# A change to a kernel

A Trainium2 kernel in Tile. Each change is traced through the code before it is run; then its result is given, and at the end why.

## The inputs

From the reference program:

~~~python
D_MODEL = 2048
BATCH = 1
SEQ = 256
DEPTH = 2
CHUNK = 64
N_META = 16
Q_BLOCK = 128
N_MIXERS = 2
RMS_EPS = 1e-6
DA_HEADS = 8
DA_HEAD_DIM = D_MODEL // (2 * DA_HEADS)
DA_V_DIM = 2 * DA_HEAD_DIM
ROPE_THETA = 500000.0
ROPE_DIM = DA_HEAD_DIM // 4
POOL_WINDOWS = (2, 4, 8, 16)
POOL_GROUPS = len(POOL_WINDOWS)
POOL_GROUP_DIM = D_MODEL // POOL_GROUPS
N_ATTN_LAYERS = (DEPTH + 1) // 2
N_POOL_LAYERS = DEPTH // 2
kernel_name = "hybrid_diffattn_pool_streaming_trunk"
_drawn_inputs = setup_inputs
def setup_inputs(seed: int = 0) -> dict:
    key = jax.random.key(seed)
    ks = jax.random.split(key, 16)
    D = D_MODEL
    f = jnp.float32
    nrm = jax.random.normal
    return {
        "x": nrm(ks[0], (BATCH, SEQ, D), f),
        "meta_tokens": nrm(ks[1], (N_META, D), f),
        "pre_norm_g": 1.0 + 0.05 * nrm(ks[2], (DEPTH, D), f),
        "post_norm_g": 1.0 + 0.05 * nrm(ks[3], (DEPTH, D), f),
        "attn_w_in": nrm(ks[4], (N_ATTN_LAYERS, D, 4 * D), f) * D ** -0.5,
        "attn_w_out": nrm(ks[5], (N_ATTN_LAYERS, D, D), f) * D ** -0.5,
        "attn_lambda_q1": 0.1 * nrm(ks[6], (N_ATTN_LAYERS, DA_HEAD_DIM), f),
        "attn_lambda_k1": 0.1 * nrm(ks[7], (N_ATTN_LAYERS, DA_HEAD_DIM), f),
        "attn_lambda_q2": 0.1 * nrm(ks[8], (N_ATTN_LAYERS, DA_HEAD_DIM), f),
        "attn_lambda_k2": 0.1 * nrm(ks[9], (N_ATTN_LAYERS, DA_HEAD_DIM), f),
        "attn_subln_g": 1.0 + 0.05 * nrm(ks[10], (N_ATTN_LAYERS, DA_V_DIM), f),
        "pool_w_in": nrm(ks[11], (N_POOL_LAYERS, D, 2 * D), f) * D ** -0.5,
        "pool_w_group": nrm(ks[12], (N_POOL_LAYERS, POOL_GROUPS, POOL_GROUP_DIM, POOL_GROUP_DIM), f) * POOL_GROUP_DIM ** -0.5,
        "pool_scale": 1.0 + 0.1 * nrm(ks[13], (N_POOL_LAYERS, D), f),
        "pool_w_out": nrm(ks[14], (N_POOL_LAYERS, D, D), f) * D ** -0.5,
    }
def setup_inputs(seed=0):
    import zlib
    import numpy as np
    out = dict(_drawn_inputs(seed))
    spreads = {}
    factors = {}
    for name, (base, spread) in spreads.items():
        noise = np.random.default_rng([zlib.crc32(name.encode()), seed]).standard_normal(out[name].shape)
        drawn = base * np.exp(spread * noise) if base else spread * noise
        out[name] = __import__('jax').numpy.asarray(drawn.astype(out[name].dtype))
    for name, factor in factors.items():
        out[name] = (out[name] * factor).astype(out[name].dtype)
    return out
~~~

## The kernel

This version passes the check below.

~~~python
import math
from contextlib import ExitStack
import numpy as np
import concourse.bass as bass
import concourse.tile as tile
from concourse import mybir
from concourse._compat import with_exitstack
F32 = mybir.dt.float32
F32R = mybir.dt.float32r
AF = mybir.ActivationFunctionType
ALU = mybir.AluOpType
AX = mybir.AxisListType
P = 128
D = 2048
KT = D // P
SEQ = 256
NMETA = 16
L = SEQ + NMETA
CHUNK = 64
NH = 8
DH = 128
ROPE = 32
THETA = 500000.0
EPS = 1e-6
WINDOWS = (2, 4, 8, 16)
LAM_INIT = 0.8 - 0.6 * math.exp(-0.3 * 0)
SCALE = DH ** -0.5
MASKED = -3.0e38
CW = 2048
TOK = ((0, 16), (16, 144), (144, 272))
WIN = (0, 16, 144)
C_PRE0, C_PRE1, C_POST0, C_SCALE, C_SUB, C_LAM, C_END = 0, 16, 32, 48, 64, 66, 70
@with_exitstack
def trunk(ctx: ExitStack, tc: tile.TileContext, hT, small, gpost1, rope, w_in, w_out, p_in, p_grp, p_out, out):
    nc = tc.nc
    dve, act, pool, pe = nc.vector, nc.scalar, nc.gpsimd, nc.tensor
    const = ctx.enter_context(tc.tile_pool(name="const", bufs=1))
    wpool = ctx.enter_context(tc.tile_pool(name="wpool", bufs=3))
    base = ctx.enter_context(tc.tile_pool(name="base", bufs=1))
    psum = ctx.enter_context(tc.tile_pool(name="psum", bufs=8, space=bass.MemoryType.PSUM))
    def bank(name):
        return psum.tile([P, 512], F32, tag="bank", name=name)
    chunks = []
    for h in range(NH):
        for t in (2 * h, 2 * h + 1, 16 + 2 * h, 17 + 2 * h, 32 + 2 * h, 33 + 2 * h):
            chunks.append(w_in[t])
    chunks += [w_in[48 + t] for t in range(KT)]
    chunks += [w_out[t] for t in range(KT)]
    order1 = []
    for t in range(KT):
        order1.append(("u", t))
        if t in (7, 10, 14):
            order1.append(("m", (7, 10, 14).index(t)))
    order1 += [("g", 0), ("m", 3)] + [("g", t) for t in range(1, KT)]
    for kind, t in order1:
        chunks.append(p_in[t] if kind == "u" else p_in[16 + t] if kind == "g" else p_grp[t])
    chunks += [p_out[t] for t in range(KT)]
    NCH = len(chunks)
    raw, halves = {}, {}
    def load(i, parts=1):
        if i >= NCH or i in raw:
            return
        t = wpool.tile([P, CW], F32, tag="raw", name=f"raw{i}", bufs=2)
        w = CW // parts
        for q in range(parts):
            nc.sync.dma_start(t[:, q * w:(q + 1) * w], chunks[i][:, q * w:(q + 1) * w])
        raw[i] = t
    def split(i, parts=1, lo=None, dst=None):
        if i >= NCH or i in halves:
            return
        load(i, parts)
        if dst is None:
            hi = wpool.tile([P, CW], F32R, tag="hi", name=f"hi{i}")
            lw = wpool.tile([P, CW], F32R, tag="lo", name=f"lo{i}")
        else:
            hi, lw = dst
        w = CW // parts
        for q in range(parts):
            s = slice(q * w, (q + 1) * w)
            act.copy(hi[:, s], raw[i][:, s])
            (lo or dve).tensor_tensor(out=lw[:, s], in0=raw[i][:, s], in1=hi.bitcast(F32)[:, s], op=ALU.subtract)
        halves[i] = (hi, lw)
    cur = [0]
    def fold(f, o):
        n = KT * L // 2
        while n >= L:
            dve.tensor_tensor(out=o if n == L else f[:, 0:n], in0=f[:, 0:n], in1=f[:, n:2 * n], op=ALU.add)
            n //= 2
    def take(ahead=True):
        i = cur[0]
        cur[0] += 1
        split(i)
        if ahead:
            split(i + 1)
            load(i + 2)
        return halves[i]
    def mm3(o, wh, wl, xh, xl, first, last):
        pe.matmul(o, wh, xh, start=first, stop=False)
        pe.matmul(o, wh, xl, start=False, stop=False)
        pe.matmul(o, wl, xh, start=False, stop=last)
    def busy(n):
        ps = bank("busy")
        for _ in range(n):
            pe.matmul(ps[:, 0:P], ones, ones, start=True, stop=True)
    sp = const.tile([P, C_END], F32, name="sp")
    nc.sync.dma_start(sp, small)
    rp = const.tile([P, 2, L], F32, name="rp")
    ident = const.tile([P, P], F32, name="ident")
    pool.memset(ident, 0.0)
    pool.affine_select(out=ident, in_=ident, pattern=[[-1, P]], compare_op=ALU.not_equal, fill=1.0,
                       base=0, channel_multiplier=1)
    ones = const.tile([P, P], F32, name="ones")
    pool.memset(ones, 1.0)
    warm = const.tile([P, 1], F32, name="warm")
    act.square(warm, ones[:, 0:1])
    ones_r = const.tile([P, P], F32R, name="ones_r")
    pool.tensor_copy(ones_r, ones)
    mhalf = const.tile([P, 3], F32, name="mhalf")
    pool.memset(mhalf, -0.5)
    rcol0 = const.tile([P, 3], F32, name="rcol0")
    lamc = const.tile([P, 1], F32, name="lamc")
    class Norm:
        def __init__(self, sq, name, r=None, more=None):
            self.pb = bank(f"rms_{name}")
            v = self.mean(sq, name, EPS)
            if more is not None:
                v = self.mean(more, name + "b", v)
            self.r = r if r is not None else const.tile([P, 3], F32, tag="nr", name=f"r_{name}")
            pool.tensor_tensor(out=self.r, in0=v, in1=mhalf, op=ALU.pow)
        def mean(self, sq, name, plus):
            c = 505 if isinstance(plus, float) else 508
            for j in range(3):
                self.last = pe.matmul(self.pb[:, c + j:c + j + 1], sq[:, WIN[j]:WIN[j] + P], ones[:, 0:1], start=True, stop=True)
            v = const.tile([P, 3], F32, tag="nv", name=f"v_{name}", bufs=2)
            if isinstance(plus, float):
                dve.tensor_scalar(out=v, in0=self.pb[:, c:c + 3], scalar1=1.0 / D, scalar2=plus, op0=ALU.mult, op1=ALU.add)
            else:
                dve.scalar_tensor_tensor(out=v, in0=self.pb[:, c:c + 3], scalar=1.0 / D, in1=plus, op0=ALU.mult, op1=ALU.add)
            return v
        def spread(self):
            for j, (a, b) in enumerate(TOK):
                pe.matmul(self.pb[:, a:b], self.r[:, j:j + 1].broadcast_to([P, P]), ident[:, 0:b - a], start=True, stop=True)
            return self.pb[:, 0:L]
    r0 = const.tile([P, L], F32, name="r0")
    xh = base.tile([P, KT, L], F32R, tag="xh", name="xh")
    xl = base.tile([P, KT, L], F32R, tag="xl", name="xl")
    oh = base.tile([P, KT, L], F32R, tag="oh", name="oh")
    ol = base.tile([P, KT, L], F32R, tag="ol", name="ol")
    on = base.tile([P, KT, L], F32, tag="big", name="on")
    busy(9)
    x0 = ExitStack()
    xp = x0.enter_context(tc.tile_pool(name="xp", bufs=1))
    xr = xp.tile([P, KT, L], F32, name="xr")
    raw01 = xp.tile([P, 2, CW], F32, name="raw01")
    sq0 = const.tile([P, L], F32, tag="sq", name="sq0")
    XC = (1, 1, 2, 4, 4, 2, 2)
    w01 = w_in.rearrange("c p f -> p c f")
    raw2 = wpool.tile([P, CW], F32, tag="raw", name="raw2", bufs=2)
    raw[0], raw[1], raw[2] = raw01[:, 0, :], raw01[:, 1, :], raw2
    a = 0
    for g, n in enumerate(XC):
        nc.sync.dma_start(xr[:, a:a + n, :], hT[:, a:a + n, :])
        nc.sync.dma_start(raw01[:, :, a * P:(a + n) * P], w01[:, 0:2, a * P:(a + n) * P])
        a += n
        if 2 <= g < 6:
            q = slice((g - 2) * 512, (g - 1) * 512)
            nc.sync.dma_start(raw2[:, q], chunks[2][:, q])
    load(3, 2)
    nc.sync.dma_start(rp, rope)
    for i in range(3):
        halves[i] = (wpool.tile([P, CW], F32R, tag="hi", name=f"hi{i}"), wpool.tile([P, CW], F32R, tag="lo", name=f"lo{i}"))
    acc0 = [bank(f"pq{i}") for i in range(5)]
    def split_part(i, s, lo):
        hi, lw = halves[i]
        act.copy(hi[:, s], raw[i][:, s])
        lo.tensor_tensor(out=lw[:, s], in0=raw[i][:, s], in1=hi.bitcast(F32)[:, s], op=ALU.subtract)
    def run_part(i, a, n):
        for k in range(a, a + n):
            mm3(acc0[i][:, 0:L], halves[i][0][:, k * P:(k + 1) * P], halves[i][1][:, k * P:(k + 1) * P],
                xh[:, k, :], xl[:, k, :], k == 0, k == KT - 1)
    a = 0
    for gi, n in enumerate(XC):
        s = slice(a * P, (a + n) * P)
        for k in range(a, a + n):
            g = sp[:, C_PRE0 + k:C_PRE0 + k + 1]
            t = act.activation(xh[:, k, :], xr[:, k, :], AF.Copy, scale=g)
            dve.scalar_tensor_tensor(out=xl[:, k, :], in0=xr[:, k, :], scalar=g, in1=xh.bitcast(F32)[:, k, :],
                                     op0=ALU.mult, op1=ALU.subtract)
            if k == a:
                split_part(0, s, dve)
                split_part(1, s, pool if gi else dve)
        for i in range(2):
            run_part(i, a, n)
        if gi >= 3:
            split_part(2, slice((gi - 3) * 512, (gi - 2) * 512), dve)
            run_part(2, 4 * (gi - 3), 4)
        a += n
    with tc.issue_after(t.ins):
        split(3, 4)
    xf = xr.rearrange("p k t -> p (k t)")
    for q in range(4):
        s = slice(4 * q * L, 4 * (q + 1) * L)
        with tc.issue_after(t.ins):
            act.square(xf[:, s], xf[:, s])
    run_part(3, 0, KT)
    split(4)
    fold(xf, sq0)
    load(5)
    load(6)
    split(5)
    run_part(4, 0, KT // 2)
    norm0 = Norm(sq0, "pre0", rcol0)
    run_part(4, KT // 2, KT // 2)
    split(6, lo=pool)
    dve.tensor_copy(r0, norm0.spread())
    dve.tensor_tensor(out=rp[:, 0, :], in0=rp[:, 0, :], in1=r0, op=ALU.mult)
    dve.tensor_tensor(out=rp[0:ROPE, 1, :], in0=rp[0:ROPE, 1, :], in1=r0[0:ROPE, :], op=ALU.mult)
    x0.close()
    l0 = ExitStack()
    att = l0.enter_context(tc.tile_pool(name="att", bufs=1))
    ssb = att.tile([P, NH, L], F32, name="ssb")
    lp = const.tile([P, 2], F32, name="lp")
    dve.tensor_tensor(out=lp, in0=sp[:, C_LAM:C_LAM + 2], in1=sp[:, C_LAM + 2:C_LAM + 4], op=ALU.mult)
    psl = bank("psl")
    pe.matmul(psl[:, 0:2], ones, lp, start=True, stop=True)
    le = const.tile([P, 2], F32, name="le")
    act.activation(le, psl[:, 0:2], AF.Exp)
    dve.scalar_tensor_tensor(out=lamc, in0=le[:, 0:1], scalar=LAM_INIT, in1=le[:, 1:2], op0=ALU.add, op1=ALU.subtract)
    sub = const.tile([P, 2], F32, name="sub")
    dve.tensor_scalar(out=sub, in0=sp[:, C_SUB:C_SUB + 2], scalar1=1.0 - LAM_INIT, scalar2=None, op0=ALU.mult)
    def proj(ps, n0, n1, rh, rl):
        wh, wl = take()
        for k in range(KT):
            mm3(ps[:, 0:n1 - n0], wh[:, k * P:(k + 1) * P], wl[:, k * P:(k + 1) * P],
                rh[:, k, n0:n1], rl[:, k, n0:n1], k == 0, k == KT - 1)
    SWAP = [(i + ROPE // 2) % ROPE for i in range(ROPE)]
    class Head:
        pass
    def qk_evac(hd, i, ps):
        dve.tensor_tensor(out=hd.qk[:, i, :], in0=ps[:, 0:L], in1=rp[:, 0, :], op=ALU.mult)
        dve.stream_shuffle(hd.sw[:, i, :], ps[0:ROPE, 0:L], SWAP)
    def qk_split(hd, s):
        dve.tensor_tensor(out=hd.sw[:, s, :], in0=hd.sw[:, s, :],
                          in1=rp[0:ROPE, 1:2, :].broadcast_to([ROPE, 2, L]), op=ALU.mult)
        dve.tensor_tensor(out=hd.qk[0:ROPE, s, :], in0=hd.qk[0:ROPE, s, :], in1=hd.sw[:, s, :], op=ALU.add)
        act.copy(hd.qkh[:, s, :], hd.qk[:, s, :])
        dve.tensor_tensor(out=hd.qkl[:, s, :], in0=hd.qk[:, s, :], in1=hd.qkh.bitcast(F32)[:, s, :], op=ALU.subtract)
    def v_evac(hd, j, ps):
        act.copy(hd.vT[:, j, :], ps[:, 0:L])
    vA = att.tile([96, 256], F32R, name="vA")
    tA = att.tile([96, L], F32R, name="tA")
    pool.memset(vA.bitcast(F32), 0.0)
    pool.memset(tA.bitcast(F32), 0.0)
    def v_turn(hd):
        pA, pB = bank(f"vA{hd.h}"), bank(f"vB{hd.h}")
        for j in range(2):
            pe.transpose(pB[:, j * P:(j + 1) * P], hd.vT[:, j, 16:144], ident)
            pe.transpose(pB[:, 256 + j * P:256 + (j + 1) * P], hd.vT[:, j, 144:272], ident)
            pe.transpose(pA[:, j * P:(j + 1) * P], hd.vT[:, j, 0:P], ident)
        hd.vh = att.tile([P, 2, 256], F32R, name=f"vh{hd.h}", tag="vh")
        hd.vl = att.tile([P, 2, 256], F32R, name=f"vl{hd.h}", tag="vl")
        for j in range(2):
            r = rcol0[:, j + 1:j + 2]
            act.activation(hd.vh[:, j, :], pB[:, 256 * j:256 * j + 256], AF.Copy, scale=r)
            dve.scalar_tensor_tensor(out=hd.vl[:, j, :], in0=pB[:, 256 * j:256 * j + 256], scalar=r,
                                     in1=hd.vh.bitcast(F32)[:, j, :], op0=ALU.mult, op1=ALU.subtract)
        r = rcol0[0:NMETA, 0:1]
        for o in (0, 32):
            act.activation(vA[o:o + NMETA, :], pA[0:NMETA, 0:256], AF.Copy, scale=r)
        dve.scalar_tensor_tensor(out=vA[64:64 + NMETA, :], in0=pA[0:NMETA, 0:256], scalar=r,
                                 in1=vA.bitcast(F32)[0:NMETA, :], op0=ALU.mult, op1=ALU.subtract)
    def scores(hd):
        h = hd.h
        hd.a = []
        for b, (q0, q1) in enumerate(TOK):
            nk, nq = q1, q1 - q0
            if b == 0:
                ps = bank(f"s{h}_0")
                pe.matmul(ps[:, 0:64], hd.qm.rearrange("p m t k -> p (m t k)"),
                          hd.qs[:, :, 2:4, 0:NMETA].rearrange("p t m k -> p m t k"), start=True, stop=True)
                s0 = att.tile([NMETA, 2, NMETA], F32, name=f"s0_{h}", tag="s0")
                for m in range(2):
                    c, r = 32 * m, 64 * m
                    dve.tensor_copy(s0[:, m, :], ps[r:r + NMETA, c:c + NMETA])
                    dve.tensor_tensor(out=s0[:, m, :], in0=s0[:, m, :], in1=ps[r:r + NMETA, c + NMETA:c + 2 * NMETA], op=ALU.add)
                    dve.tensor_tensor(out=s0[:, m, :], in0=s0[:, m, :], in1=ps[r + 32:r + 32 + NMETA, c:c + NMETA], op=ALU.add)
                S = [s0[:, m, :] for m in range(2)]
            else:
                pss = [bank(f"s{h}_{b}_{m}") for m in range(2)] if b == 2 else [bank(f"s{h}_{b}")] * 2
                off = [0, 0 if b == 2 else 256]
                S = []
                for m in range(2):
                    o = pss[m][:, off[m]:off[m] + nk]
                    qs, ks = slice(q0, q0 + P), slice(0, nk)
                    pe.matmul(o, hd.qkh[:, m, qs], hd.qkh[:, 2 + m, ks], start=True, stop=False)
                    pe.matmul(o, hd.qkh[:, m, qs], hd.qkl[:, 2 + m, ks], start=False, stop=False)
                    pe.matmul(o, hd.qkl[:, m, qs], hd.qkh[:, 2 + m, ks], start=False, stop=True)
                    S.append(o)
            mx = att.tile([P, 2], F32, name=f"mx{h}_{b}", tag=f"mx{b}")
            if b == 0:
                dve.reduce_max(mx[0:nq, :], s0, axis=AX.X)
            elif b == 2:
                for m in range(2):
                    dve.memset(pss[m][0:CHUNK, nk - CHUNK:nk], MASKED)
                    dve.reduce_max(mx[:, m:m + 1], S[m], axis=AX.X)
            else:
                two = pss[0].rearrange("p (m k) -> p m k", m=2)
                dve.memset(two[0:CHUNK, :, nk - CHUNK:nk], MASKED)
                dve.reduce_max(mx[0:nq, :], two[0:nq, :, 0:nk], axis=AX.X)
            dve.tensor_scalar(out=mx[0:nq, :], in0=mx[0:nq, :], scalar1=-SCALE, scalar2=None, op0=ALU.mult)
            e = att.tile([P, 2, nk], F32, name=f"e{h}_{b}", tag=f"e{b}")
            z = att.tile([P, 2], F32, name=f"z{h}_{b}", tag=f"z{b}")
            for m in range(2):
                act.activation(e[0:nq, m, :], S[m], AF.Exp, bias=mx[0:nq, m:m + 1], scale=SCALE, accum_out=z[0:nq, m:m + 1])
            dve.reciprocal(z[0:nq, :], z[0:nq, :])
            dve.tensor_tensor(out=z[0:nq, 1:2], in0=z[0:nq, 1:2], in1=lamc[0:nq, :], op=ALU.mult)
            act.activation(e[0:nq, 1, :], e[0:nq, 1, :], AF.Copy, scale=z[0:nq, 1:2])
            A = att.tile([P, max(nk, P)], F32, name=f"a{h}_{b}", tag=f"a{b}")
            dve.scalar_tensor_tensor(out=A[0:nq, 0:nk], in0=e[0:nq, 0, :], scalar=z[0:nq, 0:1], in1=e[0:nq, 1, :],
                                     op0=ALU.mult, op1=ALU.subtract)
            hd.a.append(A)
    def a_turn(hd):
        h = hd.h
        pA, pB = bank(f"aA{h}"), bank(f"aB{h}")
        pe.transpose(pB[:, 256:384], hd.a[2][:, 144:272], ident)
        pe.transpose(pB[:, 0:128], hd.a[1][:, 16:144], ident)
        pe.transpose(pB[:, 128:256], hd.a[2][:, 16:144], ident)
        pe.transpose(pA[0:NMETA, 0:16], hd.a[0][0:NMETA, 0:NMETA], ident[0:NMETA, 0:NMETA])
        pe.transpose(pA[:, 16:144], hd.a[1][:, 0:P], ident)
        pe.transpose(pA[:, 144:272], hd.a[2][:, 0:P], ident)
        hd.th = att.tile([P, 384], F32R, name=f"th{h}", tag="th")
        hd.tl = att.tile([P, 384], F32R, name=f"tl{h}", tag="tl")
        act.copy(hd.th, pB[:, 0:384])
        dve.tensor_tensor(out=hd.tl, in0=pB[:, 0:384], in1=hd.th.bitcast(F32), op=ALU.subtract)
        for o in (0, 64):
            act.copy(tA[o:o + NMETA, :], pA[0:NMETA, 0:L])
        dve.tensor_tensor(out=tA[32:32 + NMETA, :], in0=pA[0:NMETA, 0:L], in1=tA.bitcast(F32)[0:NMETA, :], op=ALU.subtract)
    def values(hd):
        h = hd.h
        hd.sq = att.tile([P, 2, L], F32, name=f"sq{h}", tag="e2")
        for j in range(2):
            s = slice(j * P, (j + 1) * P)
            po = bank(f"o{h}_{j}")
            pe.matmul(po[:, 0:L], vA[:, s], tA, start=True, stop=False)
            mm3(po[:, 16:272], hd.vh[:, 0, s], hd.vl[:, 0, s], hd.th[:, 0:256], hd.tl[:, 0:256], False, False)
            mm3(po[:, 144:272], hd.vh[:, 1, s], hd.vl[:, 1, s], hd.th[:, 256:384], hd.tl[:, 256:384], False, True)
            act.square(hd.sq[:, j, :], po[:, 0:L])
            act.activation(on[:, 2 * h + j, :], po[:, 0:L], AF.Copy, scale=sub[:, j:j + 1])
        dve.tensor_tensor(out=hd.sq[:, 0, :], in0=hd.sq[:, 0, :], in1=hd.sq[:, 1, :], op=ALU.add)
        hd.sh = att.tile([P, 2, L], F32R, name=f"sh{h}", tag="sh")
        act.copy(hd.sh[:, 0, :], hd.sq[:, 0, :])
        dve.tensor_tensor(out=hd.sh[:, 1, :], in0=hd.sq[:, 0, :], in1=hd.sh.bitcast(F32)[:, 0, :], op=ALU.subtract)
    def sums(hd):
        ps = bank(f"sn{hd.h}")
        pe.matmul(ps[:, 0:L], ones_r, hd.sh[:, 0, :], start=True, stop=False)
        pe.matmul(ps[:, 0:L], ones_r, hd.sh[:, 1, :], start=False, stop=True)
        dve.tensor_scalar(out=ssb[:, hd.h, :], in0=ps[:, 0:L], scalar1=1.0 / (2 * DH), scalar2=EPS, op0=ALU.mult, op1=ALU.add)
    def silu_gate(g):
        hd = heads[g // 2]
        ps = bank(f"pg{g}")
        proj(ps, 0, L, xh, xl)
        gs = att.tile([P, L], F32, name=f"gs{g}", tag="gs", bufs=2)
        dve.tensor_tensor(out=gs, in0=ps[:, 0:L], in1=r0, op=ALU.mult)
        act.activation(gs, gs, AF.Silu)
        return gs
    def gate(g, gs):
        dve.tensor_tensor(out=on[:, g, :], in0=on[:, g, :], in1=ssb[:, g // 2, :], op=ALU.mult)
        dve.tensor_tensor(out=on[:, g, :], in0=on[:, g, :], in1=gs, op=ALU.mult)
        act.copy(oh[:, g, :], on[:, g, :])
        dve.tensor_tensor(out=ol[:, g, :], in0=on[:, g, :], in1=oh.bitcast(F32)[:, g, :], op=ALU.subtract)
    heads = [Head() for _ in range(NH)]
    cur[0] = 5
    split(7, lo=pool)
    gates = {}
    for slot in range(NH * 6 + KT):
        if slot < NH * 6:
            h, i = divmod(slot, 6)
            hd = heads[h]
            if i == 0:
                hd.h = h
                hd.qk = att.tile([P, 4, L], F32, name=f"qk{h}", tag="qk")
                hd.qs = att.tile([P, 2, 4, L], F32R, name=f"qs{h}", tag="qs")
                hd.qkh, hd.qkl = hd.qs[:, 0], hd.qs[:, 1]
                hd.qm = att.tile([P, 2, 2, 32], F32R, name=f"qm{h}", tag="qm")
                hd.sw = att.tile([ROPE, 4, L], F32, name=f"sw{h}", tag="sw")
                hd.vT = att.tile([P, 2, L], F32, name=f"vT{h}", tag="vT")
            if slot < 5:
                ps = acc0[slot]
            else:
                ps = bank(f"pq{slot}")
                proj(ps, 0, L, xh, xl)
            if slot == 7:
                scores(heads[0])
                v_turn(heads[0])
            if i < 4:
                qk_evac(hd, i, ps)
                if i % 2:
                    qk_split(hd, slice(i - 1, i + 1))
                if i == 1:
                    pool.tensor_copy(hd.qm, hd.qs[:, :, 0:2, 0:32].rearrange("p t m k -> p m t k"))
            else:
                v_evac(hd, i - 4, ps)
        else:
            g = slot - NH * 6
            gates[g] = silu_gate(g)
        ph, pi = divmod(slot - 6, 6)
        if ph == 0:
            pi = pi - 1 if pi > 1 else -1
        if 0 <= ph < NH:
            hd = heads[ph]
            if pi == 0:
                scores(hd)
                v_turn(hd)
            elif pi == 2:
                a_turn(hd)
            elif pi == 3:
                values(hd)
            elif pi == 4:
                sums(hd)
                if ph >= NH - 2:
                    s = ssb[:, 0:NH - 1, :] if ph == NH - 2 else ssb[:, NH - 1:NH, :]
                    act.activation(s.rearrange("p h t -> p (h t)"), s.rearrange("p h t -> p (h t)"), AF.Sqrt)
        q = slot - (NH * 6 - 1)
        if 0 <= q < NH:
            dve.reciprocal(ssb[:, q, :], ssb[:, q, :])
        if slot >= NH * 6:
            gate(slot - NH * 6, gates.pop(slot - NH * 6))
    l0.close()
    yg = base.tile([P, KT, L], F32, tag="big", name="yg")
    l1 = ctx.enter_context(tc.tile_pool(name="l1", bufs=1))
    h1 = l1.tile([P, KT, L], F32, tag="h1", name="h1")
    for q in range(4):
        nc.sync.dma_start(h1[:, 4 * q:4 * q + 4, :], hT[:, 4 * q:4 * q + 4, :])
    gp1 = l1.tile([P, D], F32, name="gp1")
    nc.sync.dma_start(gp1, gpost1.broadcast_to([P, D]))
    sqy = const.tile([P, L], F32, tag="sq", name="sqy")
    sqz = const.tile([P, L], F32, name="sqz")
    NS = 3
    IU = cur[0] + KT
    for m in range(KT):
        ps = bank(f"py{m}")
        proj(ps, 0, L, oh, ol)
        t = sqy if m == 0 else sqz if m == KT - 1 else l1.tile([P, L], F32, tag="tmp", name=f"sqy{m}", bufs=2)
        act.square(t, ps[:, 0:L])
        if 0 < m < KT - 1:
            pool.tensor_tensor(out=sqy, in0=sqy, in1=t, op=ALU.add)
        act.activation(yg[:, m, :], ps[:, 0:L], AF.Copy, scale=sp[:, C_POST0 + m:C_POST0 + m + 1])
        if m >= KT - 5:
            if m == KT - 5:
                ht = l1.tile([P, 2, CW], F32R, tag="ht", name="w_spare")
                split(IU, dst=(ht[:, 0, :], ht[:, 1, :]))
            elif m >= KT - 3:
                split(IU + m - KT + 3)
                load(IU + m - KT + 4)
                load(IU + m - KT + 5)
    hh = base.tile([P, KT, L], F32R, tag="xh", name="hh")
    hl = base.tile([P, KT, L], F32R, tag="xl", name="hl")
    r1 = l1.tile([P, L], F32, name="r1")
    def un0(t):
        return NMETA - WINDOWS[t // 4]
    i0 = cur[0]
    cur[0] += NS
    load(i0 + NS)
    load(i0 + NS + 1)
    norm = Norm(sqy, "post0", more=sqz)
    with tc.issue_after(norm.last.ins):
        busy(5)
    pr = norm.spread()
    busy(9)
    act.copy(r0, pr)
    accu = [bank(f"pu{t}") for t in range(NS)]
    for k in range(KT):
        if k < 2:
            dve.tensor_tensor(out=yg[:, k, :], in0=yg[:, k, :], in1=pr, op=ALU.mult)
        else:
            pool.tensor_tensor(out=yg[:, k, :], in0=yg[:, k, :], in1=r0, op=ALU.mult)
        dve.tensor_tensor(out=h1[:, k, :], in0=h1[:, k, :], in1=yg[:, k, :], op=ALU.add)
        g = sp[:, C_PRE1 + k:C_PRE1 + k + 1]
        t = act.activation(hh[:, k, :], h1[:, k, :], AF.Copy, scale=g)
        if k == 4:
            gate3 = t
        dve.scalar_tensor_tensor(out=hl[:, k, :], in0=h1[:, k, :], scalar=g, in1=hh.bitcast(F32)[:, k, :],
                                 op0=ALU.mult, op1=ALU.subtract)
        for t in range(NS):
            w, n0 = halves[i0 + t], un0(t)
            mm3(accu[t][:, 0:L - n0], w[0][:, k * P:(k + 1) * P], w[1][:, k * P:(k + 1) * P],
                hh[:, k, n0:L], hl[:, k, n0:L], k == 0, k == KT - 1)
    with tc.issue_after(gate3.ins):
        split(i0 + NS)
    sq1 = const.tile([P, L], F32, tag="sq", name="sq1")
    yf, hf = yg.rearrange("p k t -> p (k t)"), h1.rearrange("p k t -> p (k t)")
    for q in range(4):
        s = slice(4 * q * L, 4 * (q + 1) * L)
        act.square(yf[:, s], hf[:, s])
    fold(yf, sq1)
    ht = l1.tile([P, 2, D], F32, tag="ht", name="ht")
    def turn_h(q):
        for b in range(2):
            ps = bank(f"ht{q}_{b}")
            for j in range(4):
                pe.transpose(ps[:, j * P:(j + 1) * P], h1[:, 4 * q + j, TOK[b + 1][0]:TOK[b + 1][1]], ident)
            act.copy(ht[:, b, 4 * q * P:(4 * q + 4) * P], ps)
    mx = base.tile([P, KT, SEQ], F32, tag="big", name="mx")
    zh = base.tile([P, KT, SEQ], F32R, tag="oh", name="zh")
    zl = base.tile([P, KT, SEQ], F32R, tag="ol", name="zl")
    def pooled(t, ps):
        w, n0 = WINDOWS[t // 4], un0(t)
        n = L - n0
        u = l1.tile([P, L], F32, tag="u", name=f"u{t}", bufs=2)
        dve.tensor_tensor(out=u[:, 0:n], in0=ps[:, 0:n], in1=r1[:, n0:L], op=ALU.mult)
        s, step, m = u, 1, n
        while step < w:
            s2 = l1.tile([P, L], F32, tag=f"s{step % 3}", name=f"s{t}_{step}")
            dve.tensor_tensor(out=s2[:, 0:m - step], in0=s[:, step:m], in1=s[:, 0:m - step], op=ALU.add)
            s, m, step = s2, m - step, step * 2
        df = l1.tile([P, SEQ], F32, tag="df", name=f"df{t}")
        dve.scalar_tensor_tensor(out=df, in0=s[:, m - SEQ:m], scalar=1.0 / w, in1=u[:, n - SEQ:n], op0=ALU.mult, op1=ALU.subtract)
        act.copy(zh[:, t, :], df)
        dve.tensor_tensor(out=zl[:, t, :], in0=df, in1=zh.bitcast(F32)[:, t, :], op=ALU.subtract)
    def mixing(gi):
        wh, wl = take()
        for j in range(4):
            ps = bank(f"pm{gi}_{j}")
            for k in range(4):
                c = k * 512 + j * P
                mm3(ps[:, 0:SEQ], wh[:, c:c + P], wl[:, c:c + P], zh[:, 4 * gi + k, :], zl[:, 4 * gi + k, :], k == 0, k == 3)
            m = 4 * gi + j
            act.activation(mx[:, m, :], ps[:, 0:SEQ], AF.Copy, scale=sp[:, C_SCALE + m:C_SCALE + m + 1])
    def gate1(t, ps):
        gs = l1.tile([P, L], F32, tag="u", name=f"gs1_{t}", bufs=2)
        dve.tensor_tensor(out=gs[:, 0:SEQ], in0=ps[:, 0:SEQ], in1=r1[:, NMETA:L], op=ALU.mult)
        act.activation(gs[:, 0:SEQ], gs[:, 0:SEQ], AF.Silu)
        dve.tensor_tensor(out=mx[:, t, :], in0=mx[:, t, :], in1=gs[:, 0:SEQ], op=ALU.mult)
        act.copy(zh[:, t, :], mx[:, t, :])
        dve.tensor_tensor(out=zl[:, t, :], in0=mx[:, t, :], in1=zh.bitcast(F32)[:, t, :], op=ALU.subtract)
    i0 = NCH - 4
    late = []
    for kind, t in order1:
        if kind == "u":
            if t >= NS:
                accu.append(bank(f"pu{t}"))
                proj(accu[t], un0(t), L, hh, hl)
                if t == NS:
                    norm1 = Norm(sq1, "pre1")
                elif t == NS + 1:
                    act.copy(r1, norm1.spread())
                    for i in range(t):
                        pooled(i, accu[i])
                if t > NS:
                    pooled(t, accu[t])
            if t in (5, 7, 9, 10):
                turn_h((5, 7, 9, 10).index(t))
        elif kind == "m":
            mixing(t)
        else:
            ps = bank(f"pv{t}")
            proj(ps, NMETA, L, hh, hl)
            if t == 8:
                rawx = l1.tile([P, 2, CW], F32, tag="h1", name="rawx")
                for q in range(2):
                    raw[i0 + q] = rawx[:, q, :]
                    nc.sync.dma_start(raw[i0 + q], chunks[i0 + q])
            if t == 0:
                late.append((t, ps))
            else:
                for a_ in late:
                    gate1(*a_)
                late = []
                gate1(t, ps)
    y = base.tile([P, 2, D], F32, tag="big", name="y")
    part_s = const.tile([P, 2, 5], F32, name="part_s")
    rf = const.tile([P, 2], F32, name="rf")
    def out_mm(ps, b, kq, wh, wl, c0=0, cn=512):
        for j in range(4):
            k = 4 * kq + j
            c = slice(512 * j + c0, 512 * j + c0 + cn)
            s = slice(b * P, b * P + P)
            pe.matmul(ps, zh[:, k, s], wh[:, c], start=k == 0, stop=False)
            pe.matmul(ps, zh[:, k, s], wl[:, c], start=False, stop=False)
            pe.matmul(ps, zl[:, k, s], wh[:, c], start=False, stop=k == KT - 1)
    def out_evac(ps, b, i, c0, cn):
        junk = l1.tile([P, 512], mybir.dt.bfloat16, name=f"junk{b}_{i}", tag="junk")
        act.activation(junk[:, 0:cn], ps[:, 0:cn], AF.Square, accum_out=part_s[:, b, i:i + 1])
        dve.tensor_tensor(out=y[:, b, c0:c0 + cn], in0=ps[:, 0:cn], in1=gp1[:, c0:c0 + cn], op=ALU.mult)
    def out_store(b):
        r = rf[:, b:b + 1]
        dve.reduce_sum(r, part_s[:, b, :], axis=AX.X)
        dve.tensor_scalar(out=r, in0=r, scalar1=1.0 / D, scalar2=EPS, op0=ALU.mult, op1=ALU.add)
        pool.tensor_tensor(out=r, in0=r, in1=mhalf[:, 0:1], op=ALU.pow)
        for n in range(4):
            c = slice(n * 512, (n + 1) * 512)
            if b and n == 3:
                act.activation(y[:, b, c], y[:, b, c], AF.Copy, scale=r)
                pool.tensor_tensor(out=ht[:, b, c], in0=ht[:, b, c], in1=y[:, b, c], op=ALU.add)
            else:
                dve.scalar_tensor_tensor(out=ht[:, b, c], in0=y[:, b, c], scalar=r, in1=ht[:, b, c],
                                         op0=ALU.mult, op1=ALU.add)
            nc.sync.dma_start(out[b * P:(b + 1) * P, c], ht[:, b, c])
    eh = base.tile([P, 2, CW], F32R, tag="xh", name="eh")
    el = base.tile([P, 2, CW], F32R, tag="xl", name="el")
    for n in range(3):
        pst = [bank(f"pz{n}_{b}") for b in range(2)]
        for kq in range(4):
            w = take()
            for b in range(2):
                out_mm(pst[b], b, kq, *w)
            if kq == 1 and n < 2:
                q = n
                split(i0 + q, dst=(eh[:, q, :], el[:, q, :]))
        for b in range(2):
            out_evac(pst[b], b, n, 512 * n, 512)
    for q in range(2, 4):
        split(i0 + q)
    for b in range(2):
        for c in range(2):
            ps = bank(f"pz3_{b}_{c}")
            for kq in range(4):
                out_mm(ps[:, 0:256], b, kq, *halves[i0 + kq], 256 * c, 256)
            out_evac(ps, b, 3 + c, 1536 + 256 * c, 256)
        out_store(b)
def _tiles(w):
    n = w.shape[1] // P
    return np.ascontiguousarray(w.reshape(KT, P, n, P).transpose(2, 1, 0, 3)).reshape(n, P, CW)
def _cols(v):
    return np.ascontiguousarray(np.asarray(v).reshape(-1, P).T)
def _rope_consts():
    pos = np.arange(L, dtype=np.float32)
    inv = np.float32(THETA) ** (-np.arange(0, ROPE, 2, dtype=np.float32) / np.float32(ROPE))
    ang = (pos[:, None] * inv[None, :].astype(np.float32)).astype(np.float32)
    c, s = np.cos(ang).T.astype(np.float32), np.sin(ang).T.astype(np.float32)
    r = np.zeros((P, 2, L), np.float32)
    r[:, 0] = 1.0
    r[0:ROPE, 0] = np.concatenate([c, c])
    r[0:ROPE, 1] = np.concatenate([-s, s])
    return r
def kernel(x, meta_tokens, pre_norm_g, post_norm_g, attn_w_in, attn_w_out, attn_lambda_q1, attn_lambda_k1,
           attn_lambda_q2, attn_lambda_k2, attn_subln_g, pool_w_in, pool_w_group, pool_scale, pool_w_out):
    import concourse.bacc as bacc
    from concourse.bass_utils import run_bass_kernel_spmd
    A = np.asarray
    h = np.concatenate([A(meta_tokens), A(x)[0]], axis=0)
    arrays = {
        "hT": np.ascontiguousarray(h.T.reshape(KT, P, L).transpose(1, 0, 2)),
        "small": np.ascontiguousarray(np.concatenate([
            _cols(A(pre_norm_g)[0]), _cols(A(pre_norm_g)[1]), _cols(A(post_norm_g)[0]), _cols(A(pool_scale)[0]),
            _cols(A(attn_subln_g)[0]), _cols(A(attn_lambda_q1)[0]), _cols(A(attn_lambda_q2)[0]),
            _cols(A(attn_lambda_k1)[0]), _cols(A(attn_lambda_k2)[0])], axis=1)),
        "gpost1": np.ascontiguousarray(A(post_norm_g)[1:2]),
        "rope": _rope_consts(),
        "w_in": _tiles(A(attn_w_in)[0]),
        "w_out": _tiles(A(attn_w_out)[0]),
        "p_in": _tiles(A(pool_w_in)[0]),
        "p_grp": np.ascontiguousarray(A(pool_w_group)[0].reshape(4, 4, P, 512).transpose(0, 2, 1, 3)).reshape(4, P, CW),
        "p_out": np.ascontiguousarray(
            A(pool_w_out)[0].reshape(4, 4, P, 4, 512).transpose(3, 0, 2, 1, 4)).reshape(16, P, CW),
    }
    nc = bacc.Bacc("TRN2", target_bir_lowering=False, num_devices=1)
    args = [nc.dram_tensor(f"in_{n}", a.shape, mybir.dt.from_np(a.dtype), kind="ExternalInput").ap()
            for n, a in arrays.items()]
    args.append(nc.dram_tensor("out_0", (SEQ, D), F32, kind="ExternalOutput").ap())
    with tile.TileContext(nc) as tc:
        trunk(tc, *args)
    r = run_bass_kernel_spmd(nc, [{f"in_{n}": a for n, a in arrays.items()}], core_ids=[0])
    return r.results[0]["out_0"].reshape(1, SEQ, D)
~~~

## The check

Each version is built for the chip and then run in the instruction-level simulator with its race detector on. The run must end, and the outputs must be finite and agree with the reference within bounds. A version can fail by a data race, a semaphore race, a deadlock, NaN or inf, wrong values, a read of memory that it has not written, or a refusal by the build. The simulator fills memory that was never written with NaN and refuses most reads of bytes that still belong to an earlier tile. Tile gives a tile its slot at its first write; tiles of one tag take their slots in the order in which the code first writes them, while other ready work may be reordered; a deadlock over slots is found when the kernel is built.

## Change 1, to the kernel above

~~~diff
--- before.py
+++ after.py
@@ -65,7 +65,7 @@
         for q in range(parts):
             nc.sync.dma_start(t[:, q * w:(q + 1) * w], chunks[i][:, q * w:(q + 1) * w])
         raw[i] = t
-    def split(i, parts=1, lo=None, dst=None):
+    def split(i, parts=1, dst=None):
         if i >= NCH or i in halves:
             return
         load(i, parts)
@@ -78,7 +78,7 @@
         for q in range(parts):
             s = slice(q * w, (q + 1) * w)
             act.copy(hi[:, s], raw[i][:, s])
-            (lo or dve).tensor_tensor(out=lw[:, s], in0=raw[i][:, s], in1=hi.bitcast(F32)[:, s], op=ALU.subtract)
+            dve.tensor_tensor(out=lw[:, s], in0=raw[i][:, s], in1=hi.bitcast(F32)[:, s], op=ALU.subtract)
         halves[i] = (hi, lw)
     cur = [0]
     def fold(f, o):
@@ -170,10 +170,10 @@
     for i in range(3):
         halves[i] = (wpool.tile([P, CW], F32R, tag="hi", name=f"hi{i}"), wpool.tile([P, CW], F32R, tag="lo", name=f"lo{i}"))
     acc0 = [bank(f"pq{i}") for i in range(5)]
-    def split_part(i, s, lo):
+    def split_part(i, s):
         hi, lw = halves[i]
         act.copy(hi[:, s], raw[i][:, s])
-        lo.tensor_tensor(out=lw[:, s], in0=raw[i][:, s], in1=hi.bitcast(F32)[:, s], op=ALU.subtract)
+        dve.tensor_tensor(out=lw[:, s], in0=raw[i][:, s], in1=hi.bitcast(F32)[:, s], op=ALU.subtract)
     def run_part(i, a, n):
         for k in range(a, a + n):
             mm3(acc0[i][:, 0:L], halves[i][0][:, k * P:(k + 1) * P], halves[i][1][:, k * P:(k + 1) * P],
@@ -187,12 +187,12 @@
             dve.scalar_tensor_tensor(out=xl[:, k, :], in0=xr[:, k, :], scalar=g, in1=xh.bitcast(F32)[:, k, :],
                                      op0=ALU.mult, op1=ALU.subtract)
             if k == a:
-                split_part(0, s, dve)
-                split_part(1, s, pool if gi else dve)
+                split_part(0, s)
+                split_part(1, s)
         for i in range(2):
             run_part(i, a, n)
         if gi >= 3:
-            split_part(2, slice((gi - 3) * 512, (gi - 2) * 512), dve)
+            split_part(2, slice((gi - 3) * 512, (gi - 2) * 512))
             run_part(2, 4 * (gi - 3), 4)
         a += n
     with tc.issue_after(t.ins):
@@ -211,7 +211,7 @@
     run_part(4, 0, KT // 2)
     norm0 = Norm(sq0, "pre0", rcol0)
     run_part(4, KT // 2, KT // 2)
-    split(6, lo=pool)
+    split(6)
     dve.tensor_copy(r0, norm0.spread())
     dve.tensor_tensor(out=rp[:, 0, :], in0=rp[:, 0, :], in1=r0, op=ALU.mult)
     dve.tensor_tensor(out=rp[0:ROPE, 1, :], in0=rp[0:ROPE, 1, :], in1=r0[0:ROPE, :], op=ALU.mult)
@@ -370,7 +370,6 @@
         dve.tensor_tensor(out=ol[:, g, :], in0=on[:, g, :], in1=oh.bitcast(F32)[:, g, :], op=ALU.subtract)
     heads = [Head() for _ in range(NH)]
     cur[0] = 5
-    split(7, lo=pool)
     gates = {}
     for slot in range(NH * 6 + KT):
         if slot < NH * 6:
@@ -397,7 +396,7 @@
                 if i % 2:
                     qk_split(hd, slice(i - 1, i + 1))
                 if i == 1:
-                    pool.tensor_copy(hd.qm, hd.qs[:, :, 0:2, 0:32].rearrange("p t m k -> p m t k"))
+                    act.copy(hd.qm, hd.qs[:, :, 0:2, 0:32].rearrange("p t m k -> p m t k"))
             else:
                 v_evac(hd, i - 4, ps)
         else:
@@ -415,7 +414,7 @@
                 a_turn(hd)
             elif pi == 3:
                 values(hd)
-            elif pi == 4:
+            elif pi == 4 + (ph == NH - 1):
                 sums(hd)
                 if ph >= NH - 2:
                     s = ssb[:, 0:NH - 1, :] if ph == NH - 2 else ssb[:, NH - 1:NH, :]
@@ -443,7 +442,7 @@
         t = sqy if m == 0 else sqz if m == KT - 1 else l1.tile([P, L], F32, tag="tmp", name=f"sqy{m}", bufs=2)
         act.square(t, ps[:, 0:L])
         if 0 < m < KT - 1:
-            pool.tensor_tensor(out=sqy, in0=sqy, in1=t, op=ALU.add)
+            dve.tensor_tensor(out=sqy, in0=sqy, in1=t, op=ALU.add)
         act.activation(yg[:, m, :], ps[:, 0:L], AF.Copy, scale=sp[:, C_POST0 + m:C_POST0 + m + 1])
         if m >= KT - 5:
             if m == KT - 5:
@@ -467,26 +466,34 @@
         busy(5)
     pr = norm.spread()
     busy(9)
-    act.copy(r0, pr)
-    accu = [bank(f"pu{t}") for t in range(NS)]
-    for k in range(KT):
-        if k < 2:
-            dve.tensor_tensor(out=yg[:, k, :], in0=yg[:, k, :], in1=pr, op=ALU.mult)
-        else:
-            pool.tensor_tensor(out=yg[:, k, :], in0=yg[:, k, :], in1=r0, op=ALU.mult)
-        dve.tensor_tensor(out=h1[:, k, :], in0=h1[:, k, :], in1=yg[:, k, :], op=ALU.add)
-        g = sp[:, C_PRE1 + k:C_PRE1 + k + 1]
-        t = act.activation(hh[:, k, :], h1[:, k, :], AF.Copy, scale=g)
-        if k == 4:
-            gate3 = t
-        dve.scalar_tensor_tensor(out=hl[:, k, :], in0=h1[:, k, :], scalar=g, in1=hh.bitcast(F32)[:, k, :],
-                                 op0=ALU.mult, op1=ALU.subtract)
-        for t in range(NS):
-            w, n0 = halves[i0 + t], un0(t)
-            mm3(accu[t][:, 0:L - n0], w[0][:, k * P:(k + 1) * P], w[1][:, k * P:(k + 1) * P],
-                hh[:, k, n0:L], hl[:, k, n0:L], k == 0, k == KT - 1)
-    with tc.issue_after(gate3.ins):
-        split(i0 + NS)
+    accu = [bank(f"pu{t}") for t in range(NS + 1)]
+    def u_part(t, k):
+        w, n0 = halves[i0 + t], un0(t)
+        mm3(accu[t][:, 0:L - n0], w[0][:, k * P:(k + 1) * P], w[1][:, k * P:(k + 1) * P],
+            hh[:, k, n0:L], hl[:, k, n0:L], k == 0, k == KT - 1)
+    halves[i0 + NS] = (wpool.tile([P, CW], F32R, tag="hi", name="hi_u"), wpool.tile([P, CW], F32R, tag="lo", name="lo_u"))
+    k = 0
+    for n in (1, 1, 2, 2, 2, 2, 2, 2, 2):
+        ks = slice(k, k + n)
+        dve.tensor_tensor(out=yg[:, ks, :], in0=yg[:, ks, :], in1=pr.unsqueeze(1).broadcast_to([P, n, L]), op=ALU.mult)
+        dve.tensor_tensor(out=h1[:, ks, :], in0=h1[:, ks, :], in1=yg[:, ks, :], op=ALU.add)
+        for j in range(k, k + n):
+            g = sp[:, C_PRE1 + j:C_PRE1 + j + 1]
+            t = act.activation(hh[:, j, :], h1[:, j, :], AF.Copy, scale=g)
+            dve.scalar_tensor_tensor(out=hl[:, j, :], in0=h1[:, j, :], scalar=g, in1=hh.bitcast(F32)[:, j, :],
+                                     op0=ALU.mult, op1=ALU.subtract)
+        for j in range(k, k + n):
+            for u in range(NS):
+                u_part(u, j)
+        k += n
+        if k in (4, 6, 8, 10):
+            with tc.issue_after(t.ins):
+                split_part(i0 + NS, slice((k - 4) * 256, (k - 2) * 256))
+        if k in (6, 8, 12, 16):
+            q = (6, 8, 12, 16).index(k)
+            for j in range(4 * q, 4 * q + 4):
+                u_part(NS, j)
+    cur[0] += 1
     sq1 = const.tile([P, L], F32, tag="sq", name="sq1")
     yf, hf = yg.rearrange("p k t -> p (k t)"), h1.rearrange("p k t -> p (k t)")
     for q in range(4):
@@ -538,9 +545,12 @@
     for kind, t in order1:
         if kind == "u":
             if t >= NS:
-                accu.append(bank(f"pu{t}"))
-                proj(accu[t], un0(t), L, hh, hl)
+                if t > NS:
+                    accu.append(bank(f"pu{t}"))
+                    proj(accu[t], un0(t), L, hh, hl)
                 if t == NS:
+                    split(cur[0])
+                    load(cur[0] + 1)
                     norm1 = Norm(sq1, "pre1")
                 elif t == NS + 1:
                     act.copy(r1, norm1.spread())
@@ -581,20 +591,18 @@
     def out_evac(ps, b, i, c0, cn):
         junk = l1.tile([P, 512], mybir.dt.bfloat16, name=f"junk{b}_{i}", tag="junk")
         act.activation(junk[:, 0:cn], ps[:, 0:cn], AF.Square, accum_out=part_s[:, b, i:i + 1])
-        dve.tensor_tensor(out=y[:, b, c0:c0 + cn], in0=ps[:, 0:cn], in1=gp1[:, c0:c0 + cn], op=ALU.mult)
-    def out_store(b):
+        def scaled():
+            dve.tensor_tensor(out=y[:, b, c0:c0 + cn], in0=ps[:, 0:cn], in1=gp1[:, c0:c0 + cn], op=ALU.mult)
+        return scaled
+    def out_store(b, y_last):
         r = rf[:, b:b + 1]
         dve.reduce_sum(r, part_s[:, b, :], axis=AX.X)
         dve.tensor_scalar(out=r, in0=r, scalar1=1.0 / D, scalar2=EPS, op0=ALU.mult, op1=ALU.add)
         pool.tensor_tensor(out=r, in0=r, in1=mhalf[:, 0:1], op=ALU.pow)
-        for n in range(4):
-            c = slice(n * 512, (n + 1) * 512)
-            if b and n == 3:
-                act.activation(y[:, b, c], y[:, b, c], AF.Copy, scale=r)
-                pool.tensor_tensor(out=ht[:, b, c], in0=ht[:, b, c], in1=y[:, b, c], op=ALU.add)
-            else:
-                dve.scalar_tensor_tensor(out=ht[:, b, c], in0=y[:, b, c], scalar=r, in1=ht[:, b, c],
-                                         op0=ALU.mult, op1=ALU.add)
+        y_last()
+        for c in (slice(0, 256), slice(256, 768), slice(768, 1280), slice(1280, D)):
+            dve.scalar_tensor_tensor(out=ht[:, b, c], in0=y[:, b, c], scalar=r, in1=ht[:, b, c],
+                                     op0=ALU.mult, op1=ALU.add)
             nc.sync.dma_start(out[b * P:(b + 1) * P, c], ht[:, b, c])
     eh = base.tile([P, 2, CW], F32R, tag="xh", name="eh")
     el = base.tile([P, 2, CW], F32R, tag="xl", name="el")
@@ -608,7 +616,7 @@
                 q = n
                 split(i0 + q, dst=(eh[:, q, :], el[:, q, :]))
         for b in range(2):
-            out_evac(pst[b], b, n, 512 * n, 512)
+            out_evac(pst[b], b, n, 512 * n, 512)()
     for q in range(2, 4):
         split(i0 + q)
     for b in range(2):
@@ -616,8 +624,10 @@
             ps = bank(f"pz3_{b}_{c}")
             for kq in range(4):
                 out_mm(ps[:, 0:256], b, kq, *halves[i0 + kq], 256 * c, 256)
-            out_evac(ps, b, 3 + c, 1536 + 256 * c, 256)
-        out_store(b)
+            scaled = out_evac(ps, b, 3 + c, 1536 + 256 * c, 256)
+            if c == 0:
+                scaled()
+        out_store(b, scaled)
 def _tiles(w):
     n = w.shape[1] // P
     return np.ascontiguousarray(w.reshape(KT, P, n, P).transpose(2, 1, 0, 3)).reshape(n, P, CW)
~~~

### Trace

1. The diff, hunk by hunk.
   - `split` loses `lo`; every low half goes to `dve`.
   - `split_part` does the same.
   - The start-up loop's calls follow, and `split(6)` moves to the vector engine.
   - `split(7, lo=pool)` is removed.
   - `hd.qm` is written by `act.copy`.
   - `sums` of head 7 moves from pi 4 to pi 5.
   - The `sqy` sum moves to `dve`.
   - The layer-1 entry is rewritten: `accu` has 4 banks, `halves[i0+3]` is allocated by hand, yg/h1 work in groups, `cur[0] += 1`.
   - In the `order1` loop, t == 3 skips `bank` and `proj`, and adds `split(cur[0])` and `load(cur[0] + 1)`.
   - `out_evac` returns a closure; `out_store` takes it and uses new column slices.

2. Does removing `split(7)` leave chunk 7 unsplit? `cur[0] = 5`. Slots 0 to 4 use `acc0`. Slot 5 calls `take`: i = 5, `split(6)` is already done, and `load(7)` runs. Slot 6: i = 6, `split(7)`, `load(8)`. Slot 7 takes 7. The hi/lo tags have 3 slots: hi7 takes hi4's slot, whose readers are `run_part(4)`, issued earlier. Each chunk is split before use.

3. `act.copy(hd.qm, ...)`: the output is [P,2,2,32] F32R and the input a rearranged 4-D view of `hd.qs` columns 0:32, maps 0:2. `qk_split(hd, slice(0,2))` at i = 1 writes both `qkh` and `qkl` in those maps before the copy. The partition comes from dim 0, three free dims follow, and both sides are SBUF. The scalar engine computes fp32 internally, and its Copy of an already rounded F32R value keeps it. Legal.

4. Move of `sums` for head 7. ph = 7 means slot - 6 in 42..47, so slots 48..53. pi 4 was slot 52; pi 5 is slot 53. Who reads `ssb[:, 7, :]`? The reciprocal loop has q = slot - 47, so q = 7 falls at slot 54, after the sqrt at slot 53. `gate(14)` runs at slot 62 and reads ssb[7] after that. Head 6 keeps pi 4 at slot 46, with reciprocals q = 0 at slot 47. For ph = 0 the pi remap gives slots 6.. : pi raw 0 gives 0, raw 1 gives 1, raw 2 gives 1, 3 gives 2, 4 gives 3, 5 gives 4; `sums` needs 4, so head 0 still runs. `hd.sh` of head 7 has no later tile of its tag. Closed.

5. `sqy` on `dve`: t is written by `act.square`, tmp has 2 bufs, and the sum orders its release. At m = 0, `t = sqy`. Same operands, another engine.

6. Layer-1 entry, halves. Before: cur = C, IU = C + 16, with 16 `take` calls. m = 11: split(IU, dst) puts U0 in `w_spare`. What hi/lo tiles does `take` open? At m = 13 take(C+13) splits C+14, then `split(IU)` is a no-op; m = 14 gives split(IU+1), m = 15 gives split(IU+2). Takes also reach ahead: m = 14 take splits C+15 and calls load(IU); m = 15 take calls split(IU) (already in halves) and load(IU+1); both loads are already in raw. So hi holds: C+15, IU+1, IU+2. The new `hi_u` takes the slot of C+15, whose readers are the m = 15 projection, issued earlier. No slot cycle.

7. Raw for chunk i0+3: is `raw[i0+NS]` present when `split_part` reads it? i0 = IU and `cur[0] += NS`; `load(i0 + NS)` and `load(i0 + NS + 1)` stand unchanged above `norm`. Raw has two slots: raw[i0+3] and raw[i0+4] follow raw[i0+1] and raw[i0+2], which were split. Both are filled by DMA. `split_part` slices are k = 4: 0:512, 6: 512:1024, 8: 1024:1536, 10: 1536:2048. All of 2048 is covered.

8. Does `u_part(NS, j)` read after the split? At k = 6, q = 0 reads j 0..3, columns 0:512, split at k = 4. At k = 8, j 4..7 need columns 512:1024, split at k = 6. At k = 12, j 8..11 need 1024:1536, split at 8. At k = 16, j 12..15 need 1536:2048, split at 10. Group sizes 1,1,2,2,2,2,2,2,2 sum to 16, and k after each is 1,2,4,6,8,10,12,14,16, so every listed value is met. hh/hl of j are written: at k = 6, j up to 5. First/last flags are k == 0 and k == 15, in order. un0(3) = 16 - 2 = 14, width 258, as for t = 0..2.

9. The loop variable `t`: inside the group loop, `t = act.activation(...)` stays an instruction because the inner loop uses `u`. The list comprehension has its own `t`. So `issue_after(t.ins)` names the group's last hh activation, and the edges reach instructions on the scalar engine; it is earlier in the code than the split. No cycle.

10. PSUM banks, 8 slots of one tag. At entry: `rms_post0`, `busy`, `busy`, pu0..pu3 make 7 tiles, with `py` banks released. `pr` now stays in use until the last group, since yg multiplies read PSUM throughout; `rms_post0` is held to k = 16. First writes follow code order. The busy banks have matmul writes only and are released after them. Then in the order1 loop: t = 3 opens `rms_pre1`. It holds pu0..pu3 (4) + rms_pre1 = 5. t = 4: bank pu4 is 6, then `act.copy(r1, spread())`, then pooled 0..4 free them. The former code reached the same set. Who orders the PE accesses against the vector reads of `pr`? They are different banks from pu0..3, and the tile is finished being written before reading. No conflict.

11. Is the first busy matmul before `r0` a concern? `r0` is no longer written from `pr`; are there later readers? `silu_gate` ended in layer 0; `pooled` and `gate1` use `r1`. None left.

12. New operand: `pr.unsqueeze(1).broadcast_to([P, n, L])`, a [P, 272] PSUM view with a middle step of 0. yg is SBUF, so there is one PSUM tensor input. Shapes [P, n, 272] match, n = 1 or 2. Is `unsqueeze` a builder method? The printed kernel does not use it, and its use here for a [P, L] view is conventional; the printed lines show nothing against it. Tile deps on h1: `h1[:, ks, :]` loaded by four DMAs, all before.

13. Chunk counter in layer 1: `cur[0] += NS` then `cur[0] += 1` gives i0+4, matching "u" 4. In the loop t = 3: `split(cur[0])` splits i0+4 and `load(i0+5)`. What is `i0` there? It is rebound to NCH - 4 later and used for late chunks; the closure `u_part` reads `i0` only before that. hi order: hi_u, hi(i0+4), reusing IU+1's slot, released by u_part(1). Then take at t = 4 gives i0+4, split i0+5 reuses IU+2's slot, load i0+6. `w_spare` shares tag `ht` with 1 buffer; `ht` is first written in `turn_h` at t = 5, after u_part(0) ended. Both are 16 KiB per partition. Closed.

14. Does `split_part` on i0+3, using `halves[i]`, collide with `split`? `halves` holds it, so later `split(i0+3)` would return. No `take` for index 3, so no double.

15. Tail. `out_evac` for n < 3 is called with `()`, so y columns 0:1536 are written. In the last block c = 0 writes 1536:1792 at once; c = 1 is run by `y_last()` inside `out_store(b, scaled)`, before the reads of y[:, b, 1280:D]. The closure binds ps, b, c0, cn as parameters of its own call, so 1792:2048 is right. `ps` for c = 1 is read by square and then by the multiply; its bank is held until then. `part_s` columns 0..4 are all written before `reduce_sum`. Slices 0:256, 256:768, 768:1280, 1280:2048 cover D once. The `r` pow on gpsimd is SBUF only. `rf` is per-column.

16. The last chunks: `raw[i0+q]` for q 0,1 come from `rawx`, tag "h1", 16 KiB against h1's 17 KiB; h1's readers are turn_h(3) at t = 10, before gate 8. `split(i0+2)`, `split(i0+3)` run after 12 takes. The 12th take looks ahead to NCH-4, already split at n = 0. Its `load` reaches NCH-3, already in raw. Unchanged.

17. Start-up on `dve`: for gi ≥ 1 `split_part(1, ...)` writes the same bytes. `xr` is squared in place by `act.square` after t, tracked by dependencies against the dve reads of `xr`. With `split(6)` on dve, the `tensor_copy` of `norm0.spread()` and later vector ops follow it in the code; split(6) needs raw6, whose slot follows raw4, read by `split(4)` earlier in code. hi6 reuses hi3, read by run_part(3), independent of what follows. No cycle.

18. Weighing. All new reads have earlier writers, and no slot order closes a loop. The riskiest new access is `u_part(NS, j)` on the hand-opened `hi_u`/`lo_u`, closed by the schedule 4/6/8/10 against 6/8/12/16; next is the broadcast of `pr` out of PSUM. The values keep the same formula with only engine and order changes. Forecast: the version should pass.

Verdict before the run: it passes the check (chance of passing: 89 in 100).

### Result

The version passed the check.

## Why change 1 passed

A near version read memory that it had not written, or went out of bounds:

~~~text
RuntimeError: Attempt to read data for sbuf tensor hh_6038 (id: 506) accessed memory that's potentially conflicting with
  - xh_86 (line 145, id: 16)
~~~

From that version to this one:

~~~diff
--- before.py
+++ after.py
@@ -490,6 +490,7 @@
             with tc.issue_after(t.ins):
                 split_part(i0 + NS, slice((k - 4) * 256, (k - 2) * 256))
-        if k in (6, 8, 10, 12):
-            for j in range(2 * k - 12, 2 * k - 8):
+        if k in (6, 8, 12, 16):
+            q = (6, 8, 12, 16).index(k)
+            for j in range(4 * q, 4 * q + 4):
                 u_part(NS, j)
     cur[0] += 1
~~~

The easiest place to break is the fourth accumulator, `accu[3]`, fed by `u_part(NS, j)` inside the group loop. Each call reads `hh[:, j, n0:L]` and `hl[:, j, n0:L]`. The inner loop writes those slabs group by group, so after a group ending at k only slabs 0 to k-1 exist. The passing lines run j = 4q to 4q+3 at k = 6, 8, 12, 16. The highest j is then 3, 7, 11, 15, always below k. The weight columns are ready too: `split_part` at k = 4, 6, 8, 10 covers 512 columns each time.

The near version ran `range(2 * k - 12, 2 * k - 8)` at k = 6, 8, 10, 12. That gives 0..3, 4..7, 8..11 and 12..15. Its column splits were in time, but at k = 10 slabs 10 and 11 were unwritten, and at k = 12 all of 12 to 15 were. `hh` is a new tile of tag "xh" in a pool with `bufs=1`, so those bytes still belonged to `xh`. The message names exactly `hh_6038` against `xh_86`; the first offending j is likely 10. The deciding rule, that a read of bytes still owned by an earlier tile is refused, comes from the stated check and the message; the slab order comes from the code. On a chip (not run), the matmul would likely consume old `xh` values.

The trace in hindsight. The forecast was right. Step 8 decided it, and step 18 named the right access, but the activation side was tested only at k = 6 ("at k = 6, j up to 5"). The later trips were closed on weight columns, a test the near version also meets. The missing facts are slabs 0..7 written at k = 8, 0..11 at k = 12 and 0..15 at k = 16.

Step 4 is false in "raw 0 gives 0, raw 1 gives 1": `pi - 1 if pi > 1 else -1` gives -1 for both. Head 0's scores come from the explicit call at slot 7; the `sums` conclusion stands.

Step 12 left `unsqueeze` as an assumption about the builder; the pass settles that it builds with the zero-step broadcast.

To carry over. When a matmul chain is interleaved with the loop that produces its operands, compare the highest index each trip reads with the highest written so far, for the activation slabs as well as the weight columns, on every trip.
